# A change to a kernel

A Trainium2 kernel in raw Bass. Each change is traced through the code before it is run; then its result is given, and at the end why.

## The inputs

From the reference program:

~~~python
D_MODEL = 1024
BATCH = 1
SEQ = 512
DEPTH = 2
PLE_DIM = 256
HEAD_DIM = 64
SB_WIDTH = D_MODEL // 4
SB_HEADS = SB_WIDTH // HEAD_DIM
MLA_WIDTH = D_MODEL // 2
MLA_HEADS = MLA_WIDTH // HEAD_DIM
MLA_NOPE_DIM = 64
MLA_ROPE_DIM = 32
MLA_V_DIM = HEAD_DIM
MLA_Q_RANK = 384
MLA_KV_RANK = 256
CONV_WIDTH = D_MODEL // 4
CONV_K = 3
MIX_WIDTH = SB_WIDTH + MLA_WIDTH + CONV_WIDTH
IN_SIZES = (SB_WIDTH, SB_WIDTH, SB_WIDTH,
            MLA_Q_RANK, MLA_KV_RANK, MLA_ROPE_DIM,
            CONV_WIDTH, CONV_WIDTH, CONV_WIDTH)
IN_WIDTH = sum(IN_SIZES)
D_FF = 2816
Q_BLOCK = 128
ROPE_BASE = 10000.0
EPS = 1e-6
NEG_INF = -1e30
DEPTH_2 = 1
POOL_WINDOWS = (2, 4, 8, 16)
POOL_GROUPS = len(POOL_WINDOWS)
POOL_WIDTH = D_MODEL // 2
POOL_GROUP_DIM = POOL_WIDTH // POOL_GROUPS
RNN_WIDTH = D_MODEL
RNN_HEADS = 16
RNN_HEAD_DIM = RNN_WIDTH // RNN_HEADS
RNN_CONV = 4
LRU_C = 8.0
D_FF_2 = 3 * D_MODEL
FFN_CONV = 3
N_BRANCH = 2
RMS_EPS = 1e-6
IN_POOL = POOL_WIDTH
def setup_inputs(seed=0):
    out = dict(first_inputs(seed))
    for name, value in second_inputs(seed + 1).items():
        if name != "x":
            out[name + "_2"] = value
    return out
def setup_inputs(seed=0):
    import zlib
    import numpy as np
    out = dict(_drawn_inputs(seed))
    spreads = {}
    factors = {'g_mla_q': 7.43,
     'g_mla_kv': 4.621,
     'g_ffn2_post': 2.736,
     'g_ple_pre': 3.691,
     'g_mix_post_2': 2.882,
     'pool_scale_2': 3.359,
     'b_rg_gates_2': 50.554,
     'g_ffn_post_2': 3.14,
     'ffn_conv_b_2': 8.0,
     'g_ple_gate_2': 8.0,
     'g_ple_post_2': 6.029,
     'conv_b_2': 3.296}
    for name, (base, spread) in spreads.items():
        noise = np.random.default_rng([zlib.crc32(name.encode()), seed]).standard_normal(out[name].shape)
        drawn = base * np.exp(spread * noise) if base else spread * noise
        out[name] = __import__('jax').numpy.asarray(drawn.astype(out[name].dtype))
    for name, factor in factors.items():
        out[name] = (out[name] * factor).astype(out[name].dtype)
    return out
~~~

## The kernel

This version passes the check below. Parts that the changes do not touch are left out, as marked.

~~~python
from contextlib import ExitStack
import numpy as np
import concourse.bass as bass
from concourse import mybir
F32 = mybir.dt.float32
F32R = mybir.dt.float32r
BF16 = mybir.dt.bfloat16
I32 = mybir.dt.int32
ACT = mybir.ActivationFunctionType
ALU = mybir.AluOpType
AXX = mybir.AxisListType.X
P = 128
T = 512
TC = T // P
D = 1024
DC = D // P
LAYERS = 2
FF = 2816
FF2 = 3072
EPS = 1e-6
NRAW = 2
FIRST = 8
NSPLIT = 4
UNIT = 1024
# ... lines 25 to 27 left out
ROPE = 32
QK = HD + ROPE
# ... lines 30 to 32 left out
POOL_WINDOWS = (2, 4, 8, 16)
NEG_INF = -1e30
ROPE_BASE = 10000.0
# ... lines 36 to 41 stand in the diff
    def done(self, *events):
        self.count += self.step
        for event in events:
            assert self.table.get(event, self.count) == self.count, event
            self.table[event] = self.count
        return self.handle, self.step
    def at(self, *event):
        return self.handle, self.table[event] if self.counted else 1
# ... lines 50 to 68 left out
def layer_of(s):
    return s // 4
class Weights:
    def __init__(self, a):
        self.a, self.units, self.place = a, [], {}
# ... lines 74 to 82 left out
    def add(self, key, *parts):
        self.place[key] = len(self.units)
        self.units.append(parts)
    def rows(self, name, layer, first, k, col, width):
        source = self.a[name][layer, first:first + k * P, col:col + width]
        return source.rearrange("(k p) n -> p k n", p=P), (k, width)
    def heads(self, name, layer, first, width, lo, hi):
        source = self.a[name][layer, first:first + P, :].rearrange("p (h c) -> p h c", c=width)
        return source[:, :, lo:hi], (MLA_HEADS, hi - lo)
    def ffn(self, s):
        l = layer_of(s) if s < 8 else 0
        gate, up, down, width, shift = (
# ... lines 95 to 100 stand in the diff
        for k in range(width // P):
            self.add((s, "down", k), self.rows(down, l, k * P, 1, 0, D))
    def mix(self, s):
        l = layer_of(s)
        for no, (col, width) in enumerate(((512, 512), (1024, 512), (1440, 512), (1952, 256), (0, 512))):
# ... lines 106 to 136 left out
    def first(self, s):
# ... lines 138 to 145 left out
    def tiles(self):
        own = {u: NSPLIT + i for s in range(len(STAGES)) for i, u in enumerate(self.held(s))}
        own.update({u: 2 * NSPLIT + i for s in (4, 8) for i, u in enumerate(self.first(s)[:2])})
        tile, before, last, ring = [], [], {}, 0
        for u in range(len(self.units)):
            t = own.get(u, ring % NSPLIT)
            ring += u not in own
            tile.append(t)
# ... lines 154 to 166 stand in the diff
            assert cursor[0] <= nc.sbuf_usable_end, (cursor[0], nc.sbuf_usable_end)
            return start
        def at(name, shape, dt, offset):
            return nc.alloc_sbuf_tensor_at(name, shape, dt, offset=int(offset))
        def sb(name, shape, dt=F32):
            size = 4
            for n in shape[1:]:
                size *= n
            return at(name, shape, dt, take(size))
        X = sb("X", [P, DC, T])
        halves_at = cursor[0]
        HH = sb("HH", [P, DC, T], F32R)
        HL = sb("HL", [P, DC, T], F32R)
        hid_at = take(96 * KB)
        raw = [sb(f"raw{i}", [P, UNIT]) for i in range(NRAW)]
        WH = [sb(f"WH{i}", [P, UNIT], F32R) for i in range(NSPLIT)]
        WL = [sb(f"WL{i}", [P, UNIT], F32R) for i in range(NSPLIT)]
        R = sb("R", [P, T])
        RP = sb("RP", [P, T])
        g_at = cursor[0]
        G = [sb(f"G{i}", [P, T]) for i in range(2)]
        U = [sb(f"U{i}", [P, T]) for i in range(2)]
# ... lines 189 to 195 left out
        first_gains = sb("first_gains", [P, DC])
        eps = sb("eps", [P, 1])
        tiny = sb("tiny", [P, 1])
        first_means = sb("first_means", [P, 16])
# ... lines 200 to 205 stand in the diff
        ntri = consts[:, 3 * P:4 * P]
        mask01 = consts[:, 4 * P:5 * P]
# ... lines 208 to 213 left out
        sinT = at("sinT", [P, T], F32, rope_at + 2 * KB)
        def hid_tile(name, shape, kb, dt=F32):
# ... lines 216 to 223 stand in the diff
        QM = hid_tile("QM", [P, MLA_HEADS, T], 12)
        KM = hid_tile("KM", [P, MLA_HEADS, T], 28)
# ... lines 226 to 243 left out
        PTOK = hid_tile("PTOK", [P, 2, T], 44)
# ... lines 245 to 249 left out
        SQC = hid_tile("SQC", [P, 4, HALF], 44)
        E = hid_tile("E", [P, DC, T], 28)
        SQY = [hid_tile(f"SQY{i}", [P, HALF], 24 + i) for i in range(2)]
# ... lines 253 to 256 left out
        TOTAL_Y = [U[0][:, h * HALF:(h + 1) * HALF] for h in range(2)]
# ... lines 258 to 274 left out
        pw = at("pw", [P, TC, P], F32, rope_at)
        lam = at("lam", [P, 3, 8], F32, rope_at + 2 * KB)
# ... lines 277 to 283 stand in the diff
        act = sem("s_scalar")
        vec = sem("s_vector")
        pool = sem("s_gpsimd")
        params_in = sem("s_params", 16)
        gains_in = sem("s_first_gains", 16)
        consts_in = sem("s_consts", 16)
        first_gate_in = [sem(f"s_first_gate{i}", 16) for i in range(5)]
        x_in = [sem(f"s_x_chunk{i}", 16) for i in range(DC)]
        x_second_in = sem("s_x_second_halves", 16)
        pos_in = sem("s_positions", 16)
        tokens_in = sem("s_tokens", 16)
        rope_in = sem("s_rope", 16)
        small_in = sem("s_small", 16)
# ... lines 297 to 302 stand in the diff
        first_row = 0
        for name, k in layer_rows:
# ... lines 305 to 307 left out
        for part in second_rows:
# ... lines 309 to 316 left out
        def pre_gain(s, n):
            if s == 0:
                return first_gains[:, n:n + 1]
            if s > 7:
                return gain(("g_mix_pre", "g_ffn_pre", "g_ple_gate")[s - 8], s, n)
            return gain(("g_ffn1_pre", "g_mix_pre", "g_ffn2_pre", "g_ple_pre")[s % 4], s, n)
# ... lines 323 to 330 left out
        def part(h):
            return slice(h * HALF, (h + 1) * HALF)
# ... lines 333 to 343 left out
        y_place = {q: i for i, q in enumerate(y_order)}
        def y_at(s, h, n):
# ... lines 346 to 352 stand in the diff
                e.wait_ge(*pe.at("unit", W[s, "down", (11, 5, 9, 13)[tile_of[u] - NSPLIT]]))
            elif s is not None and STAGES[s] == "mix":
                e.wait_ge(*pe.at("unit", W[s, "out", 0]))
            elif u in first_units[4] + first_units[8] and tile_of[u] >= 2 * NSPLIT:
                e.wait_ge(*pe.at("unit", W[3 if u in first_units[4] else 7, "proj", 1]))
            elif before_in_tile[u] is not None:
# ... lines 359 to 365 stand in the diff
            n = W.size(u)
            e.wait_ge(*high.at(u))
            e.tensor_tensor(WL[tile_of[u]][:, 0:n], raw[raw_of(u)][:, 0:n], WH[tile_of[u]][:, 0:n].bitcast(F32),
                            ALU.subtract).then_inc(*low.done((u,)))
# ... lines 370 to 374 left out
        MIX_AHEAD = {s: [W[s, "in", no, kp] for no in range(1, 5) for kp in range(4)] +
# ... lines 376 to 379 left out
        STEPS = MLA_HEADS // 2 * TC
# ... lines 381 to 388 left out
        def value_bank(t):
            return (2, 3, 6, 7)[t]
# ... lines 391 to 409 stand in the diff
            if u == 0:
                for j in range(2):
                    e.dma_start(tile[:, j:j + 1, :], source[:, j:j + 1, :]).then_inc(*first_gate_in[j].done((0, j)))
                    e.dma_start(X[:, j, part(0)], a["x"][j][:, part(0)]).then_inc(*x_in[j].done(("x", 0, j)))
                e.dma_start(X[:, 0:2, part(1)], a["x"][0:2, :, part(1)].rearrange("c p t -> p c t")).then_inc(
                    *x_second_in.done(("x", 1)))
            else:
                e.dma_start(tile, source).then_inc(*first_gate_in[u + 1].done((u,)))
                for n in (2 * u, 2 * u + 1):
                    e.dma_start(X[:, n, :], a["x"][n]).then_inc(*x_in[n].done(("x", n)))
        def sync_between(e, u):
            if u == 4:
# ... lines 422 to 428 stand in the diff
                    e.wait_ge(*vec.at("k_rope", s))
                    e.wait_ge(*vec.at("v_turned", s, 1))
                    e.dma_start(KM[rows32, :, :], KR[rows32, :].unsqueeze(1).to_broadcast([ROPE, MLA_HEADS, T])
# ... lines 432 to 464 left out
        def trio(e, o, wh, wl, ah, al, start, stop, skip=False):
            e.matmul(o, wh, ah, start=start, stop=False, skip_group_check=skip)
            e.matmul(o, wl, ah, start=False, stop=False, skip_group_check=skip)
            return e.matmul(o, wh, al, start=False, stop=stop, skip_group_check=skip)
        def high_of(u):
            return WH[tile_of[u]]
        def low_of(u):
            return WL[tile_of[u]]
# ... lines 473 to 516 left out
        def tensor_group(e, s, name, units, cols, banks, free, after={}, early=None):
# ... lines 518 to 540 left out
            def chunk(u, i, j, columns):
                kc, c = 2 * u + j, cols(i, j)
                return trio(e, ps[i][:, columns], high_of(u)[:, c], low_of(u)[:, c], HH[:, kc, columns],
                            HL[:, kc, columns], kc == 0 and i in (1, 3), kc == DC - 1)
# ... lines 545 to 565 left out
        def tensor_first_group(e, s, name, cols, free):
            units = first_units[s]
# ... lines 568 to 591 left out
        def group_banks(g):
            return range(4) if g % 2 == 0 else range(4, DC)
        def second_free(s):
            if STAGES[s] == "ple":
                return [[act.at("y_scale", s, 1)], [vec.at("gated", s, 1, 5)], [vec.at("gated", s, 1, 6)]]
            return [[act.at("y_scale", s, 1)], [y_at(s, 1, 5)], [y_at(s, 1, 6)]]
# ... lines 598 to 601 left out
        def tensor_first_rows(e, units, operand, ready, free, banks=range(DC)):
# ... lines 603 to 631 left out
        def tensor_last_rows(e, s, units, operand, ready, free, banks=range(DC)):
# ... lines 633 to 635 left out
            for h in range(2):
                order = ([(k, b) for k in held for b in range(4)] + [(k, b) for b in range(4, DC) for k in held]
                         if h == 0 else [(k, b) for b in range(DC) for k in held])
                for k, b in order:
                    u = units[k]
                    if h == 0 and b == 0:
                        e.wait_ge(*low.at(u))
                        for wait in ready(k):
                            e.wait_ge(*wait)
# ... lines 645 to 650 left out
                    events = ([("y", s, h, b)] if k == nk - 1 else []) + ([("unit", u)] if h and b == DC - 1 else [])
                    if events:
                        last.then_inc(*pe.done(*events))
                    if h and b == 2 and k == nk - 1:
# ... lines 655 to 660 stand in the diff
                first = (i % 2) * 512 + j * 256 + (i // 2) * P
                return slice(first, first + P)
# ... lines 663 to 676 stand in the diff
            return PTH2 if s == LAST else PTH
        def token_low(s):
            return PTL2 if s == LAST else PTL
        def tensor_embeddings(e, s, c, first_bank, free):
            u = W[s, "proj", c]
            e.wait_ge(*low.at(u))
            e.wait_ge(*vec.at("tokens_low", s))
            for i in range(4):
                b = first_bank + i
                for wait in free[i]:
                    e.wait_ge(*wait)
# ... lines 688 to 701 left out
            tensor_group(e, s, "gate", [W[s, "gate", 0, kp] for kp in range(4)], wide, range(4),
                         [[act.at("embedding", s, b)] for b in range(4)], {(3, 1, 0): both_squares})
        def tensor_ple(e, s):
            tensor_first_gates(e, s)
            units = [W[s, "gate", 1, kp] for kp in range(4)]
            def products(h, i, kp, squares=False):
# ... lines 708 to 731 left out
        def tensor_last(e, s):
            tensor_first_gates(e, s)
            units = [W[s, "gate", 1, kp] for kp in range(4)]
            for i in range(4):
                b = 4 + i
                e.wait_ge(*{6: act.at("embedding_scale"), 7: act.at("x_scale", s)}.get(b, act.at("embedding", s, b)))
                for h, columns in enumerate(LAST_COLUMNS if i == 3 else (slice(0, T),)):
                    if h:
                        e.wait_ge(*vec.at("gated", s, 3))
                    target = ps[3 if h else b][:, columns]
# ... lines 742 to 756 left out
        def tensor_mix(e, s):
# ... lines 758 to 761 left out
            def keys_rope():
                e.wait_ge(*vec.at("rope_weights", s, DC - 1))
                e.wait_ge(*act.at("x_scale", s))
                for kc in range(DC):
                    rows = slice(kc % 4 * ROPE, kc % 4 * ROPE + ROPE)
# ... lines 767 to 987 left out
        def tensor_mix2(e, s):
# ... lines 989 to 1023 left out
            units = [W[s, "pool_out", k] for k in range(4)]
# ... lines 1025 to 1038 left out
                        [[vec.at("pool_gated", s, b)] for b in range(DC)])
            tensor_last_rows(e, s, [W[s, "o", k] for k in range(8)],
                        lambda k: (HH[:, k, :], HL[:, k, :]), lambda k: [vec.at("merged_low", s, k)],
# ... lines 1042 to 1049 stand in the diff
            e.wait_ge(*pe.at("x_squares", s))
            inverse_root(e, R[:], ps[7][:], D, "x_scale", s)
        def scalar_x_sum_high(e, s):
            e.wait_ge(*vec.at("x_sum", s))
# ... lines 1054 to 1060 stand in the diff
                target = SQC[:, n - 4, :]
            elif n:
                i = y_place[s, h, n]
                target = SQY[i % 2][:]
                if STAGES[s] == "ple" and n < 6:
                    e.wait_ge(*vec.at("y_sum", s, 1, 3))
                elif i >= 2:
                    e.wait_ge(*vec.at("y_sum", *y_order[i - 2]))
            e.activation(target, source, ACT.Square).then_inc(*act.done(("y_square", s, h, n)))
        def scalar_products(e, s, h, n):
            e.wait_ge(*pe.at("y", s, h, n))
            scalar_y_square(e, s, h, n, ps[n][:, part(h)])
            e.activation(Y[:, n, part(h)], ps[n][:, part(h)], ACT.Copy, scale=post_gain(s, n)).then_inc(*act.done(
# ... lines 1074 to 1170 left out
        def scalar_first_high(e, u, c, *event):
            e.activation(WH[tile_of[u]][:, c], raw[raw_of(u)][:, c], ACT.Copy).then_inc(*high.done(event))
        def scalar_first_input(e, n, columns, *halves):
            e.activation(HH[:, n, columns], X[:, n, columns], ACT.Copy, scale=pre_gain(0, n)).then_inc(*act.done(
                *[("h_high", 0, h, n) for h in halves]))
        def scalar_masks(e):
            e.wait_ge(*consts_in.at("consts"))
            e.wait_ge(*pe.at("warm"))
            for i, c0 in enumerate((0, 5 * P, 6 * P)):
                e.activation(masks[:, i, :], consts[:, c0:c0 + P], ACT.Copy).then_inc(*act.done(("masks", i)))
            e.wait_ge(*act.at("masks", 2))
            e.activation(round_ones[:], ones, ACT.Copy).then_inc(*act.done(("round_ones",)))
        def scalar_tables(e):
# ... lines 1184 to 1190 stand in the diff
                ahead = ([W[s, "gu", g + 1, kp] for kp in range(4)] if g < n_groups - 1 else
                         [W[s, "down", k] for k in range(4)])
                if g == 1 and s in (2, 6):
                    scalar_tokens(e, s + 1, PTOK)
# ... lines 1195 to 1219 left out
        def scalar_tokens(e, s, tokens):
            e.wait_ge(*tokens_in.at("tokens", s))
            if s == LAST:
                e.wait_ge(*pe.at("unit", W[s - 1, "down", 15]))
            e.activation(token_high(s)[:], tokens[:], ACT.Copy).then_inc(*act.done(("tokens_high", s)))
# ... lines 1225 to 1227 left out
        def scalar_ple(e, s):
            units = first_units[s + 1]
# ... lines 1230 to 1293 left out
        def scalar_mix(e, s):
            ahead = list(MIX_AHEAD[s])
# ... lines 1296 to 1583 left out
        def vector_tables(e):
            e.wait_ge(*pos_in.at("positions"))
            e.tensor_copy(ang[:], posi[:]).then_inc(*vec.done(("angle", 0)))
            e.wait_ge(*consts_in.at("consts"))
            e.wait_ge(*vec.at("angle", 0))
            e.tensor_scalar(ang[:], ang[:], inv, None, ALU.mult).then_inc(*vec.done(("angle",)))
            for name, t, quarter in (("sin", sinT, 0.0), ("cos", cosT, 0.25)):
                e.wait_ge(*(vec.at("angle") if name == "sin" else vec.at("sin")))
                e.tensor_scalar(turns[:], ang[:], 1.0 / TWO_PI, quarter, ALU.mult, ALU.add).then_inc(*vec.done((name, 0)))
                e.wait_ge(*vec.at(name, 0))
                e.tensor_scalar(turns[:], turns[:], MAGIC, MAGIC, ALU.add, ALU.subtract).then_inc(*vec.done((name, 1)))
                e.wait_ge(*vec.at(name, 1))
                stt(e, t[:], turns[:], -C1, ang[:], ALU.mult, ALU.add).then_inc(*vec.done((name, 2)))
                for i, c in enumerate((-C2, -C3)):
                    e.wait_ge(*vec.at(name, 2 + i))
                    stt(e, t[:], turns[:], c, t[:], ALU.mult, ALU.add).then_inc(*vec.done((name, 3 + i)))
                e.wait_ge(*vec.at(name, 4))
                e.tensor_scalar(t[:], t[:], quarter * TWO_PI, 3.1415925, ALU.add, ALU.min).then_inc(*vec.done((name, 5)))
                e.wait_ge(*vec.at(name, 5))
                e.tensor_scalar(t[:], t[:], -3.1415925, None, ALU.max).then_inc(*vec.done((name,)))
# ... lines 1604 to 1610 left out
        def vector_x_sum(e, s, h, m):
# ... lines 1612 to 1617 left out
            if m == 3 and h == 1:
                for half in range(2):
                    e.wait_ge(*vec.at("x_pairs", s, half, 3))
                e.tensor_tensor(TZ[:, :, part(0)], TZ[:, :, part(0)], TZ[:, :, part(1)], ALU.add).then_inc(*vec.done(
                    ("x_sum", s)))
        def vector_x_sum_low(e, s):
            e.wait_ge(*act.at("x_sum_high", s))
            e.tensor_tensor(two(XSL), TZ[:, :, part(0)], two(XSH).bitcast(F32), ALU.subtract).then_inc(*vec.done(
                ("x_sum_low", s)))
# ... lines 1627 to 1635 stand in the diff
            if STAGES[s] == "ple":
                for n in (2 * m, 2 * m + 1):
                    e.wait_ge(*vec.at("y", s, h, n))
                    y = Y[:, n, part(h)]
# ... lines 1640 to 1661 left out
        def vector_end(e, s):
# ... lines 1663 to 1705 left out
        def vector_tokens(e, s, tokens):
            e.wait_ge(*act.at("tokens_high", s))
            e.tensor_tensor(token_low(s)[:], tokens[:], token_high(s)[:].bitcast(F32), ALU.subtract).then_inc(*vec.done(
# ... lines 1709 to 1715 stand in the diff
                ahead = ([W[s, "gu", g + 1, kp] for kp in range(4)] if g < n_groups - 1 else
                         [W[s, "down", k] for k in range(4)])
# ... lines 1718 to 1723 left out
                if g == 0:
                    e.wait_ge(*act.at("x_scale", s))
# ... lines 1726 to 1756 left out
        def vector_conv_columns(e, s, g):
            taps = par[:, cs["ffn_conv_w_2"]:cs["ffn_conv_w_2"] + 72].rearrange("p (k c) -> p k c", k=3)
            bias = cs["ffn_conv_b_2"] + 2 * g
# ... lines 1760 to 1777 left out
        def vector_ple(e, s):
            units = first_units[s + 1]
# ... lines 1780 to 2329 left out
        def gpsimd_mix2(e, s):
            for g in range(4):
                width = POOL_WINDOWS[g]
# ... lines 2333 to 2336 left out
                while step < width:
                    dst = U[side]
# ... lines 2339 to 2356 left out
        def _(e):
            sync_program(e)
        @block.scalar
        def _(e):
            scalar_program(e)
        @block.vector
        def _(e):
            vector_program(e)
        @block.gpsimd
        def _(e):
            gpsimd_program(e)
        @block.tensor
        def _(e):
# ... lines 2370 to 2401 left out
def layout(inputs):
# ... lines 2403 to 2408 left out
    rows = [v[name][l].reshape(k, P) for l in range(LAYERS) for name, k in layer]
# ... lines 2410 to 2412 left out
    v["params"] = np.ascontiguousarray(np.concatenate(rows).T)
    v["constants"] = constant_table()
    return v
# ... lines 2416 to 2422 stand in the diff
        aps[name] = nc.dram_tensor(f"in_{name}", v.shape, mybir.dt.from_np(v.dtype), kind="ExternalInput").ap()
    out = nc.dram_tensor("out_x", (DC, P, T), F32, kind="ExternalOutput").ap()
# ... lines 2425 to 2427 left out
~~~

## The check

Each version is built for the chip and then run in the instruction-level simulator with its race detector on. The run must end, and the outputs must be finite and agree with the reference within bounds. A version can fail by a data race, a semaphore race, a deadlock, NaN or inf, wrong values, a read of memory that it has not written, or a refusal by the build. The simulator fills memory that was never written with NaN and refuses most reads of bytes that still belong to an earlier tile. The race detector takes semaphore waits and drains, with what follows from them, as order. Queue order serves between TensorE's matmuls and transposes, except in the row-tile case below; on another engine it does not order a compute instruction's write after an earlier compute instruction's read, whatever the distance. It also counts as data races, when nothing orders them, two engines on one PSUM bank and 32-partition quadrant, reads included; two matmuls from different row tiles of one tiling mode into one bank and quadrant; and two Pool instructions in which different Q7 cores both read or both write the same 16 partitions, the cores being counted from each operand's start partition. A wait on an engine's compute instruction covers its earlier compute instructions. Most reads of SBUF or PSUM bytes last written under another tensor's name are refused, padding included.

## Change 1, to the kernel above

~~~diff
--- before.py
+++ after.py
@@ -36,6 +36,13 @@
 CONSTS = 8 * P + 1 + 16 + 64
 KB = 1024
 HALF = T // 2
+SEVEN = (0, 2, 4, 6)
+SEVEN_GROUPS = range(2, 10)
+PHASES = 7
+EXTRA = 4
+QUARTERS = ((0, 0), (0, 1), (1, 1), (1, 0))
+SPLIT_OF = ((0, 0), (0, 0), (0, 0), (1, 0), (0, 1), (1, 1), (0, 0))
+FREED = ((0, 1), (1, 1), (1, 0), (0, 0))
 class Signal:
     def __init__(self, handle, step=1):
         self.handle, self.step, self.count, self.table, self.counted = handle, step, 0, {}, False
@@ -95,6 +102,10 @@
             ("w_up_2", "w_up_2", "w_down_2", FF2, FF2) if s > 8 else
             ("w1_gate", "w1_up", "w1_down", FF, 0) if s % 4 == 0 else ("w2_gate", "w2_up", "w2_down", FF, 0))
         for g in range(width // 256):
+            if s in SEVEN and g in SEVEN_GROUPS:
+                for ph in range(PHASES):
+                    self.add((s, "seven", g, ph))
+                continue
             for kp in range(4):
                 self.add((s, "gu", g, kp), self.rows(gate, l, kp * 256, 2, g * 256, 256),
                          self.rows(up, l, kp * 256, 2, g * 256 + shift, 256))
@@ -154,13 +165,51 @@
             before.append(last.get(t))
             last[t] = u
         return tile, before
+    def quarter(self, s, g, q):
+        parts = []
+        for name in (("w1_gate", "w1_up") if s % 4 == 0 else ("w2_gate", "w2_up")):
+            rows = self.a[name][layer_of(s), :, g * 256 + q[1] * P:g * 256 + (q[1] + 1) * P]
+            parts.append((rows.rearrange("(k j p) n -> p k j n", j=2, p=P)[:, :, q[0], :], (4, P)))
+        return parts
+    def loads(self):
+        names = {u: key for key, u in self.place.items()}
+        order, slot_of, held_by, turn, queue = [], {}, {}, 0, []
+        def load(key, parts, slot, stage=None):
+            order.append((key, parts, slot, held_by.get(slot), stage))
+            slot_of[key], held_by[slot] = slot, key
+        for u, parts in enumerate(self.units):
+            name = names[u]
+            s = name[0]
+            if name[1] == "seven":
+                if name[3]:
+                    continue
+                first = name[2] == SEVEN_GROUPS[0]
+                if first:
+                    queue = [NRAW + FIRST + EXTRA - 1, turn, 1 - turn, *range(NRAW + FIRST, NRAW + FIRST + EXTRA - 1)]
+                    untouched = set(queue[3:])
+                for q in QUARTERS:
+                    slot = queue.pop(0)
+                    load((s, name[2], q), self.quarter(s, name[2], q), slot, s if slot in untouched else None)
+                    untouched.discard(slot)
+                queue += [slot_of[s, name[2], q] for q in FREED]
+            elif s in SEVEN and name[1] == "gu" and name[2] > SEVEN_GROUPS[-1]:
+                slot = queue.pop(0)
+                load(u, parts, slot)
+                queue.append(slot)
+                turn = min(range(NRAW), key=queue.index)
+            elif u < FIRST:
+                load(u, parts, NRAW + u)
+            else:
+                load(u, parts, turn)
+                turn = 1 - turn
+        return order, slot_of
     def size(self, u):
-        return sum(shape[0] * shape[1] for _, shape in self.units[u])
+        return sum(shape[0] * shape[1] for _, shape in self.units[u]) or UNIT
 def build_program(nc, a, out):
     with ExitStack() as ctx:
         def sem(name, step=1):
             return Signal(ctx.enter_context(nc.semaphore(name)), step)
-        cursor = [16 * KB + 128]
+        cursor = [KB + 128]
         def take(size):
             start = cursor[0]
             cursor[0] += (size + 31) // 32 * 32
@@ -200,6 +249,11 @@
         stats = sb("stats", [P, 12])
         masks = sb("masks", [P, 3, P], BF16)
         fw_cols = sb("fw_cols", [P, 4, 2])
+        spare_raw = sb("spare_raw", [P, UNIT])
+        P1C = sb("P1C", [P, 2, HALF])
+        Q5C = sb("Q5C", [P, 2, HALF])
+        VE = sb("VE", [P, T])
+        C = at("C", [P, 2, 2, 2, HALF], F32, g_at)
         ident = consts[:, 0:P]
         ones = consts[:, P:2 * P]
         nones = consts[:, 2 * P:3 * P]
@@ -216,8 +270,16 @@
             return at(name, shape, dt, hid_at + kb * KB)
         HIDH = hid_tile("HIDH", [P, 24, T], 0, F32R)
         HIDL = hid_tile("HIDL", [P, 24, T], 48, F32R)
+        HIDF = hid_tile("HIDF", [P, 22, T], 0)
+        HIDL_LOW = hid_tile("HIDL_LOW", [P, 22, T], 0, F32R)
+        HIDH_HIGH = hid_tile("HIDH_HIGH", [P, 22, T], 48, F32R)
+        HF = hid_tile("HF", [P, DC, T], 8)
+        SH = hid_tile("SH", [P, 4, 4, HALF], 48, F32R)
+        SF = hid_tile("SF", [P, 4, 4, HALF], 64)
+        SL = hid_tile("SL", [P, 4, 4, HALF], 64, F32R)
         Y = hid_tile("Y", [P, DC, T], 0)
         raw += [hid_tile(f"first_raw{i}", [P, UNIT], 28 + 4 * i) for i in range(FIRST)]
+        raw += [hid_tile(f"extra_raw{i}", [P, UNIT], 80 + 4 * i) for i in range(EXTRA - 1)] + [spare_raw]
         QS = hid_tile("QS", [P, 2, T], 0)
         KS = hid_tile("KS", [P, 2, T], 4)
         VS = hid_tile("VS", [P, TC, 256], 8)
@@ -277,7 +339,7 @@
         CG = [at(f"CG{j}", [P, T], F32, rope_at + 2 * KB * j) for j in range(2)]
         banks = ctx.enter_context(nc.psum_tensor("banks", [P, DC, T], F32))
         ps = [banks[:, i, :] for i in range(DC)]
-        landed = [sem(f"s_weights_landed{i}", 16) for i in range(NRAW + FIRST)]
+        landed = [sem(f"s_weights_landed{i}", 16) for i in range(NRAW + FIRST + EXTRA)]
         high = sem("s_weights_high")
         low = sem("s_weights_low")
         pe = sem("s_tensor")
@@ -297,6 +359,8 @@
         stored = sem("s_stored", 16)
         W = Weights(a)
         tile_of, before_in_tile = W.tiles()
+        loads, slot_of = W.loads()
+        product_of = {W[s, "seven", g, ph]: (s, g, ph) for s in SEVEN for g in SEVEN_GROUPS for ph in range(PHASES)}
         first_units = [W.first(s) for s in range(len(STAGES))]
         layer_rows, second_rows = param_rows()
         cp, cs, widths = {}, {}, []
@@ -346,7 +410,23 @@
             return (vec if STAGES[s] == "ple" else act).at("y", s, h, n)
         held_units = [W.held(s) for s in range(len(STAGES))]
         def raw_of(u):
-            return NRAW + u if u < FIRST else u % NRAW
+            if u in product_of:
+                s, g, ph = product_of[u]
+                return slot_of[s, g, SPLIT_OF[ph]]
+            return slot_of[u]
+        def raw_quarter(s, g, q):
+            return raw[slot_of[s, g, q]]
+        def quarter_landed(s, g, q):
+            return landed[slot_of[s, g, q]].at((s, g, q))
+        def slot_free(key):
+            if isinstance(key, int):
+                return low.at(key)
+            s, g, q = key
+            if q == (1, 0):
+                return vec.at("weight_sum", s, g, 6)
+            return low.at(W[s, "seven", g, {(0, 1): 4, (1, 1): 5, (0, 0): 6}[q]])
+        def third(bank):
+            return ps[bank][:].rearrange("p (u c) -> p u c", u=2)
         def tiles_free(e, u):
             s = next((s for s in range(len(STAGES)) if u in held_units[s]), None)
             if s is not None and STAGES[s] == "ffn":
@@ -359,7 +439,11 @@
                 e.wait_ge(*pe.at("unit", before_in_tile[u]))
         def split_high(e, u):
             n = W.size(u)
-            e.wait_ge(*landed[raw_of(u)].at(u))
+            if u not in product_of:
+                e.wait_ge(*landed[raw_of(u)].at(u))
+            else:
+                s, g, ph = product_of[u]
+                e.wait_ge(*(quarter_landed(s, g, SPLIT_OF[ph]) if ph in (0, 3, 5) else vec.at("weight_sum", s, g, ph)))
             tiles_free(e, u)
             e.activation(WH[tile_of[u]][:, 0:n], raw[raw_of(u)][:, 0:n], ACT.Copy).then_inc(*high.done((u,)))
         def split_low(e, u):
@@ -391,19 +475,21 @@
         def sb_weights(p):
             return SW if p else SW_FIRST[:, :, 2:2 + TC, :]
         def sync_program(e):
-            for u, parts in enumerate(W.units):
-                sync_between(e, u)
-                if u >= FIRST + NRAW:
-                    e.wait_ge(*low.at(u - NRAW))
-                start = 0
+            for key, parts, slot, earlier, stage in loads:
+                sync_between(e, key)
+                if stage is not None:
+                    e.wait_ge(*pe.at("gate_up0", stage, 3))
+                elif earlier is not None:
+                    e.wait_ge(*slot_free(earlier))
+                start, size = 0, sum(shape[0] * shape[1] for _, shape in parts)
                 for source, (k, width) in parts:
-                    tile = raw[raw_of(u)][:, start:start + k * width]
+                    tile = raw[slot][:, start:start + k * width]
                     tile = tile.rearrange("p (k n) -> p k n", k=k)
-                    if u in first_units[0] and start == 0:
-                        sync_first_gate(e, u, tile, source)
+                    if key in first_units[0] and start == 0:
+                        sync_first_gate(e, key, tile, source)
                     else:
-                        e.dma_start(tile, source).then_inc(*landed[raw_of(u)].done(
-                            (u,) if start + k * width == W.size(u) else (u, start)))
+                        e.dma_start(tile, source).then_inc(*landed[slot].done(
+                            (key,) if start + k * width == size else (key, start)))
                     start += k * width
             sync_store(e)
         def sync_first_gate(e, u, tile, source):
@@ -422,7 +508,7 @@
                 e.dma_start(par[:], a["params"]).then_inc(*params_in.done(("params",)))
                 e.dma_start(consts[:], a["constants"]).then_inc(*consts_in.done(("consts",)))
             if u == W[0, "down", 6]:
-                e.wait_ge(*vec.at("hidden_low", 0, FF // P - 1))
+                e.wait_ge(*vec.at("hidden", 0, FF // P - 1))
                 e.dma_start(posi[:], a["positions"].to_broadcast([P, T])).then_inc(*pos_in.done(("positions",)))
             for s in (1, 5):
                 if u == W[s, "key"]:
@@ -655,6 +741,36 @@
                         tensor_first_squares(e, s)
         def wide(i, j):
             return slice(j * 512 + i * P, j * 512 + i * P + P)
+        def group_free(s, g):
+            if s in SEVEN and g in SEVEN_GROUPS:
+                return [[act.at("c21", s, g)], [vec.at("c11", s, g)], [vec.at("c12", s, g)],
+                        [vec.at("evacuated", s, g % 2, 3)]]
+            return [[vec.at("evacuated", s, g, i)] for i in range(4)]
+        def tensor_seven(e, s, g):
+            x, y, z = group_banks(g)[:3]
+            x_free, y_free, z_free, _ = group_free(s, g - 2)
+            def chunk(j, t):
+                return lambda kp: (HH[:, 2 * kp + j, part(t)], HL[:, 2 * kp + j, part(t)])
+            def summed(i):
+                return lambda kp: (SH[:, i, kp, :], SL[:, i, kp, :])
+            products = ((x, True, chunk(0, 0), x_free),
+                        (z, True, summed(0), [*z_free, vec.at("input_low", s, 0)]),
+                        (x, False, summed(1), [act.at("p1", s, g), vec.at("input_low", s, 1)]),
+                        (y, True, chunk(1, 0), y_free),
+                        (x, False, summed(2), [act.at("u2", s, g), vec.at("input_low", s, 2)]),
+                        (z, False, summed(3), [act.at("q5", s, g), vec.at("input_low", s, 3)]),
+                        (x, False, chunk(1, 1), [act.at("u3", s, g)]))
+            for ph, (bank, opens, operand, waits) in enumerate(products):
+                u = W[s, "seven", g, ph]
+                e.wait_ge(*low.at(u))
+                for wait in waits:
+                    e.wait_ge(*wait)
+                for up in range(2):
+                    for kp in range(4):
+                        c = slice(up * T + kp * P, up * T + (kp + 1) * P)
+                        last = trio(e, ps[bank][:, part(up)], high_of(u)[:, c], low_of(u)[:, c], *operand(kp),
+                                    opens and up == kp == 0, kp == 3, not (opens and up == 0))
+                last.then_inc(*pe.done(("seven", s, g, ph), ("unit", u)))
         def tensor_ffn(e, s):
             n_groups = groups(s)
             def cols(i, j):
@@ -663,14 +779,21 @@
             tensor_first_group(e, s, "gate_up0", cols, rows_free(s - 1) if s else [[]] * 4)
             for g in range(1, n_groups):
                 if g > 1:
-                    free = [[vec.at("evacuated", s, g - 2, i)] for i in range(4)]
+                    free = group_free(s, g - 2)
                 else:
-                    free = second_free(s - 1) + [[act.at("x_scale", s)]] if s else [[], [], [], [act.at("x_scale", s)]]
+                    free = (second_free(s - 1) if s else [[], [], []]) + [[act.at("x_scale", s)]]
+                    if s in SEVEN:
+                        free[3].append(vec.at("variance", s))
+                if s in SEVEN and g in SEVEN_GROUPS:
+                    tensor_seven(e, s, g)
+                    continue
                 tensor_group(e, s, f"gate_up{g}", [W[s, "gu", g, kp] for kp in range(4)], cols, group_banks(g), free,
                              early=(lambda: tensor_x_squares(e, s)) if g == 1 else None)
             tensor_last_rows(e, s, [W[s, "down", k] for k in range(2 * n_groups)],
-                             lambda k: (HIDH[:, k, :], HIDL[:, k, :]), lambda k: [vec.at("hidden_low", s, k)],
-                             [[vec.at("evacuated", s, n_groups - (1 if b in group_banks(n_groups - 1) else 2), b % 4)]
+                             lambda k: ((HIDH_HIGH if s in SEVEN else HIDH)[:, k, :],
+                                        (HIDL_LOW if s in SEVEN else HIDL)[:, k, :]),
+                             lambda k: [vec.at("hidden_low", s, k)],
+                             [group_free(s, n_groups - (1 if b in group_banks(n_groups - 1) else 2))[b % 4]
                               for b in range(DC)],
                              [*group_banks(n_groups), *group_banks(n_groups - 1)])
         def token_high(s):
@@ -1042,8 +1165,11 @@
                         [[vec.at("lru_gated", s, b)] for b in range(DC)])
         def ln_exp_table(e):
             e.preload_act_table_set("natural_log_exp_and_others")
-        def inverse_root(e, dst, source, width, *event):
-            e.activation(dst, source, ACT.Ln, bias=eps[:, 0:1], scale=1.0 / width).then_inc(*act.done((*event, "ln")))
+        def inverse_root(e, dst, source, width, *event, floor=True):
+            if floor:
+                e.activation(dst, source, ACT.Ln, bias=eps[:, 0:1], scale=1.0 / width).then_inc(*act.done((*event, "ln")))
+            else:
+                e.activation(dst, source, ACT.Ln, scale=1.0 / width).then_inc(*act.done((*event, "ln")))
             e.wait_ge(*act.at(*event, "ln"))
             e.activation(dst, dst, ACT.Exp, scale=-0.5).then_inc(*act.done(event))
         def scalar_x_scale(e, s):
@@ -1054,7 +1180,7 @@
             e.activation(two(XSH), TZ[:, :, part(0)], ACT.Copy).then_inc(*act.done(("x_sum_high", s)))
         def scalar_y_scale(e, s, h, bank):
             e.wait_ge(*pe.at("y_squares", s, h))
-            inverse_root(e, RP[:, part(h)], ps[bank][:, part(0)], D, "y_scale", s, h)
+            inverse_root(e, RP[:, part(h)], ps[bank][:, part(0)], D, "y_scale", s, h, floor=s not in SEVEN)
         def scalar_y_square(e, s, h, n, source):
             target = TOTAL_Y[h]
             if STAGES[s] == "ple" and h and n > 3:
@@ -1184,7 +1310,102 @@
             for name, table in (("sin", sinT), ("cos", cosT)):
                 e.wait_ge(*vec.at(name))
                 e.activation(table[:], table[:], ACT.Sin).then_inc(*act.done((name,)))
+        def after_seven(s, g, i):
+            return W[s, "seven", g + 1, i] if g < SEVEN_GROUPS[-1] else W[s, "gu", g + 1, i]
+        def scalar_sums(e, s):
+            e.wait_ge(*vec.at("x", s, 1, 3) if s else vec.at("h_low", 0, 1, 7))
+            for n in range(DC):
+                e.activation(HF[:, n, :], X[:, n, :], ACT.Copy, scale=pre_gain(s, n)).then_inc(*act.done(
+                    ("h_full", s, n)))
+        def scalar_sum_high(e, s, i):
+            e.wait_ge(*vec.at("input_sum", s, i))
+            if s == 0 and i == 0:
+                e.wait_ge(*low.at(FIRST - 1))
+            e.activation(SH[:, i, :, :], SF[:, i, :, :], ACT.Copy).then_inc(*act.done(("input_high", s, i)))
+        def scalar_copy(e, s, g, name, ph, bank, target, *waits):
+            e.wait_ge(*pe.at("seven", s, g, ph))
+            for wait in waits:
+                e.wait_ge(*wait)
+            e.activation(target, third(bank), ACT.Copy).then_inc(*act.done((name, s, g)))
+        def scalar_silu(e, s, g, j):
+            e.wait_ge(*vec.at("evacuated", s, g, 2 * j))
+            e.activation(G[j][:], G[j][:], ACT.Silu).then_inc(*act.done(("gate", s, g, j)))
+        def scalar_silu_half(e, s, g, t):
+            e.wait_ge(*vec.at("gate_scaled", s, g, t))
+            e.activation(C[:, 0, t, :, :], C[:, 0, t, :, :], ACT.Silu).then_inc(*act.done(("gate_half", s, g, t)))
+        def scalar_hidden_high(e, s, k):
+            e.wait_ge(*vec.at("hidden", s, k))
+            if k == 0:
+                e.wait_ge(*pe.at("seven", s, SEVEN_GROUPS[-1], 5))
+            if k == 16:
+                e.wait_ge(*low.at(W[s, "gu", SEVEN_GROUPS[-1] + 1, 3]))
+            e.activation(HIDH_HIGH[:, k, :], HIDF[:, k, :], ACT.Copy).then_inc(*act.done(("hidden_high", s, k)))
+        def scalar_c21(e, s, g):
+            scalar_copy(e, s, g, "c21", 6, group_banks(g)[0], C[:, :, 1, 0, :])
+        def scalar_seven(e, s):
+            ahead = [W[s, "gu", 1, kp] for kp in range(4)]
+            last = SEVEN_GROUPS[-1]
+            split_high(e, ahead[0])
+            scalar_x_sum_high(e, s)
+            split_high(e, ahead[1])
+            scalar_sums(e, s)
+            scalar_x_scale(e, s)
+            split_high(e, ahead[2])
+            split_high(e, ahead[3])
+            if s in (2, 6):
+                scalar_tokens(e, s + 1, PTOK)
+            scalar_silu(e, s, 0, 0)
+            scalar_silu(e, s, 0, 1)
+            scalar_sum_high(e, s, 0)
+            scalar_sum_high(e, s, 1)
+            for i in range(3):
+                split_high(e, after_seven(s, 1, i))
+                if i < 2:
+                    scalar_sum_high(e, s, 2 + i)
+            for g in SEVEN_GROUPS:
+                x, y, z = group_banks(g)[:3]
+                first = g == SEVEN_GROUPS[0]
+                if not first:
+                    scalar_c21(e, s, g - 1)
+                split_high(e, W[s, "seven", g, 3])
+                if first:
+                    scalar_silu(e, s, 1, 0)
+                    scalar_silu(e, s, 1, 1)
+                else:
+                    scalar_silu_half(e, s, g - 1, 1)
+                scalar_copy(e, s, g, "p1", 0, x, P1C[:], *([] if first else [vec.at("c11", s, g - 1)]))
+                split_high(e, W[s, "seven", g, 4])
+                scalar_copy(e, s, g, "q5", 1, z, Q5C[:], *([] if first else [vec.at("c22", s, g - 1)]))
+                split_high(e, W[s, "seven", g, 5])
+                scalar_copy(e, s, g, "u2", 2, x, C[:, :, 0, 1, :],
+                            vec.at("hidden", s, 3) if first else vec.at("hidden_half", s, g - 1, 0))
+                split_high(e, W[s, "seven", g, 6])
+                split_high(e, after_seven(s, g, 0))
+                scalar_copy(e, s, g, "u3", 4, x, C[:, :, 1, 1, :],
+                            vec.at("hidden", s, 3) if first else vec.at("hidden_half", s, g - 1, 1))
+                split_high(e, after_seven(s, g, 1))
+                split_high(e, after_seven(s, g, 2))
+                scalar_silu_half(e, s, g, 0)
+            scalar_c21(e, s, last)
+            split_high(e, W[s, "gu", last + 1, 3])
+            scalar_silu_half(e, s, last, 1)
+            for k in range(4):
+                for i in range(3):
+                    scalar_hidden_high(e, s, 3 * k + i)
+                split_high(e, W[s, "down", k])
+            scalar_silu(e, s, last + 1, 0)
+            scalar_silu(e, s, last + 1, 1)
+            for k in range(4, FF // P):
+                split_high(e, W[s, "down", k])
+                if 8 + k < FF // P:
+                    scalar_hidden_high(e, s, 8 + k)
+                if s == 0 and k == 10:
+                    scalar_tables(e)
+            scalar_end(e, s)
         def scalar_ffn(e, s):
+            if s in SEVEN:
+                scalar_seven(e, s)
+                return
             n_groups = groups(s)
             second = s > 8
             for g in range(n_groups):
@@ -1627,9 +1848,12 @@
         def vector_y_sum(e, s, h, n):
             e.wait_ge(*act.at("y_square", s, h, n))
             if n > 1:
-                e.wait_ge(*vec.at("y_sum", s, h, n - 1))
+                e.wait_ge(*(vec.at("y_floor", s, h) if n == 2 and s in SEVEN else vec.at("y_sum", s, h, n - 1)))
             e.tensor_tensor(TOTAL_Y[h], TOTAL_Y[h], SQY[y_place[s, h, n] % 2][:], ALU.add).then_inc(*vec.done(
                 ("y_sum", s, h, n)))
+            if n == 1 and s in SEVEN:
+                e.wait_ge(*vec.at("y_sum", s, h, 1))
+                e.tensor_tensor(TOTAL_Y[h], TOTAL_Y[h], VE[:, part(h)], ALU.add).then_inc(*vec.done(("y_floor", s, h)))
         def vector_x(e, s, h, m, then=None):
             if m == 0:
                 e.wait_ge(*act.at("y_scale", s, h))
@@ -1709,7 +1933,146 @@
                 ("tokens_low", s)))
         def scaled(e, o, bank, s, *event):
             return e.tensor_tensor(o, ps[bank][:], R[:], ALU.mult).then_inc(*vec.done(event))
+        def vector_variance(e, s):
+            e.wait_ge(*pe.at("x_squares", s))
+            e.tensor_scalar(VE[:], ps[7][:], EPS / P, EPS * EPS * D / P, ALU.mult, ALU.add).then_inc(*vec.done(
+                ("variance", s)))
+        def vector_sums(e, s):
+            def quarter(t, j):
+                return HF[:, j:DC:2, part(t)]
+            def put(i, one, other, op):
+                e.tensor_tensor(SF[:, i, :, :], one, other, op).then_inc(*vec.done(("input_sum", s, i)))
+            e.wait_ge(*act.at("h_full", s, DC - 1))
+            put(0, quarter(1, 0), quarter(1, 1), ALU.subtract)
+            put(2, quarter(0, 0), quarter(1, 0), ALU.subtract)
+            e.wait_ge(*vec.at("input_sum", s, 0))
+            put(1, SF[:, 0, :, :], quarter(0, 0), ALU.subtract)
+            e.wait_ge(*vec.at("input_sum", s, 1))
+            if s == 4:
+                e.wait_ge(*pe.at("unit", first_units[4][0]))
+            put(3, quarter(0, 1), SF[:, 1, :, :], ALU.add)
+        def vector_sum_low(e, s, i):
+            e.wait_ge(*act.at("input_high", s, i))
+            e.tensor_tensor(SL[:, i, :, :], SF[:, i, :, :], SH[:, i, :, :].bitcast(F32), ALU.subtract).then_inc(
+                *vec.done(("input_low", s, i)))
+        def vector_weight_sum(e, s, g, ph):
+            if g > SEVEN_GROUPS[-1]:
+                return
+            into, other = {1: ((0, 0), (0, 1)), 2: ((0, 0), (1, 1)), 4: ((0, 1), (1, 1)), 6: ((0, 0), (1, 0))}[ph]
+            e.wait_ge(*quarter_landed(s, g, other))
+            target = raw_quarter(s, g, into)
+            e.tensor_tensor(target[:], target[:], raw_quarter(s, g, other)[:], ALU.add).then_inc(*vec.done(
+                ("weight_sum", s, g, ph)))
+        def vector_gate_scale(e, s, g, j):
+            e.wait_ge(*pe.at(f"gate_up{g}", s, 2 * j))
+            scaled(e, G[j][:], group_banks(g)[2 * j], s, "evacuated", s, g, 2 * j)
+        def vector_hidden(e, s, g, j):
+            e.wait_ge(*act.at("gate", s, g, j))
+            e.wait_ge(*pe.at(f"gate_up{g}", s, 2 * j + 1))
+            e.tensor_tensor(HIDF[:, 2 * g + j, :], G[j][:], ps[group_banks(g)[2 * j + 1]][:], ALU.mult).then_inc(
+                *vec.done(("evacuated", s, g, 2 * j + 1), ("hidden", s, 2 * g + j)))
+        def vector_c11(e, s, g):
+            e.wait_ge(*act.at("p1", s, g))
+            e.wait_ge(*pe.at("seven", s, g, 3))
+            e.tensor_tensor(C[:, :, 0, 0, :], P1C[:], third(group_banks(g)[1]), ALU.add).then_inc(*vec.done(
+                ("c11", s, g)))
+        def vector_c22(e, s, g):
+            e.wait_ge(*act.at("u3", s, g))
+            e.tensor_tensor(C[:, :, 1, 1, :], Q5C[:], C[:, :, 1, 1, :], ALU.subtract).then_inc(*vec.done(("c22", s, g)))
+        def vector_c12(e, s, g):
+            e.wait_ge(*act.at("u2", s, g))
+            e.wait_ge(*pe.at("seven", s, g, 5))
+            e.tensor_tensor(C[:, :, 0, 1, :], third(group_banks(g)[2]), C[:, :, 0, 1, :], ALU.subtract).then_inc(
+                *vec.done(("c12", s, g)))
+        def vector_half_scale(e, s, g, t):
+            if t:
+                e.wait_ge(*act.at("c21", s, g))
+                e.wait_ge(*vec.at("c22", s, g))
+            else:
+                e.wait_ge(*vec.at("c11", s, g))
+                e.wait_ge(*vec.at("c12", s, g))
+            e.tensor_tensor(C[:, 0, t, :, :], C[:, 0, t, :, :], R[:, part(t)].unsqueeze(1).to_broadcast([P, 2, HALF]),
+                            ALU.mult).then_inc(*vec.done(("gate_scaled", s, g, t)))
+        def vector_half_hidden(e, s, g, t):
+            e.wait_ge(*act.at("gate_half", s, g, t))
+            e.tensor_tensor(HIDF[:, 2 * g:2 * g + 2, part(t)], C[:, 0, t, :, :], C[:, 1, t, :, :], ALU.mult).then_inc(
+                *vec.done(("hidden_half", s, g, t), *([("hidden", s, 2 * g), ("hidden", s, 2 * g + 1)] if t else [])))
+        def vector_hidden_low(e, s, k):
+            e.wait_ge(*act.at("hidden_high", s, k))
+            e.tensor_tensor(HIDL_LOW[:, k, :], HIDF[:, k, :], HIDH_HIGH[:, k, :].bitcast(F32), ALU.subtract).then_inc(
+                *vec.done(("hidden_low", s, k)))
+        def vector_seven(e, s):
+            ahead = [W[s, "gu", 1, kp] for kp in range(4)]
+            last = SEVEN_GROUPS[-1]
+            split_low(e, ahead[0])
+            vector_x_sum_low(e, s)
+            split_low(e, ahead[1])
+            vector_sums(e, s)
+            vector_variance(e, s)
+            split_low(e, ahead[2])
+            e.wait_ge(*act.at("x_scale", s))
+            vector_gate_scale(e, s, 0, 0)
+            vector_gate_scale(e, s, 0, 1)
+            split_low(e, ahead[3])
+            if s in (2, 6):
+                vector_tokens(e, s + 1, PTOK)
+            vector_hidden(e, s, 0, 0)
+            vector_hidden(e, s, 0, 1)
+            vector_sum_low(e, s, 0)
+            vector_sum_low(e, s, 1)
+            for i in range(3):
+                split_low(e, after_seven(s, 1, i))
+                if i < 2:
+                    vector_weight_sum(e, s, 2, i + 1)
+                    vector_sum_low(e, s, 2 + i)
+            for g in SEVEN_GROUPS:
+                vector_weight_sum(e, s, g, 4)
+                if g == SEVEN_GROUPS[0]:
+                    vector_gate_scale(e, s, 1, 0)
+                    vector_gate_scale(e, s, 1, 1)
+                    split_low(e, W[s, "seven", g, 3])
+                    vector_hidden(e, s, 1, 0)
+                    vector_hidden(e, s, 1, 1)
+                else:
+                    vector_half_scale(e, s, g - 1, 1)
+                    split_low(e, W[s, "seven", g, 3])
+                    vector_half_hidden(e, s, g - 1, 1)
+                split_low(e, W[s, "seven", g, 4])
+                split_low(e, W[s, "seven", g, 5])
+                vector_weight_sum(e, s, g, 6)
+                split_low(e, W[s, "seven", g, 6])
+                vector_c11(e, s, g)
+                split_low(e, after_seven(s, g, 0))
+                vector_weight_sum(e, s, g + 1, 1)
+                split_low(e, after_seven(s, g, 1))
+                vector_c22(e, s, g)
+                vector_weight_sum(e, s, g + 1, 2)
+                vector_c12(e, s, g)
+                vector_half_scale(e, s, g, 0)
+                split_low(e, after_seven(s, g, 2))
+                vector_half_hidden(e, s, g, 0)
+            vector_half_scale(e, s, last, 1)
+            split_low(e, W[s, "gu", last + 1, 3])
+            vector_half_hidden(e, s, last, 1)
+            for k in range(4):
+                for i in range(3):
+                    vector_hidden_low(e, s, 3 * k + i)
+                split_low(e, W[s, "down", k])
+            for j in range(2):
+                vector_gate_scale(e, s, last + 1, j)
+            for j in range(2):
+                vector_hidden(e, s, last + 1, j)
+            for k in range(4, FF // P):
+                split_low(e, W[s, "down", k])
+                if 8 + k < FF // P:
+                    vector_hidden_low(e, s, 8 + k)
+                if s == 0 and k == 10:
+                    vector_tables(e)
+            vector_end(e, s)
         def vector_ffn(e, s):
+            if s in SEVEN:
+                vector_seven(e, s)
+                return
             n_groups = groups(s)
             second = s > 8
             for g in range(n_groups):
@@ -2416,7 +2779,7 @@
 def kernel(**inputs):
     import concourse.bacc as bacc
     from concourse.bass_utils import run_bass_kernel_spmd
-    nc = bacc.Bacc("TRN2", target_bir_lowering=False, num_devices=1)
+    nc = bacc.Bacc("TRN2", target_bir_lowering=False, num_devices=1, dynamic_dma_scratch_size=KB)
     arrays, aps = {}, {}
     for name, v in layout(inputs).items():
         arrays[f"in_{name}"] = v
~~~

### Trace

1. The diff, hunk by hunk.
 - Constants: seven-product groups 2..9 in stages 0, 2, 4, 6.
 - `ffn`: placeholder units `(s,"seven",g,ph)`.
 - `quarter`, `loads`, `size`: a load order with slots 0..13; `cursor` starts at 1 KiB+128.
 - New SBUF: `spare_raw`, `P1C`, `Q5C`, `VE`; `C` over G/U; `HIDF`, `HF`, `SH`, `SF`, `SL`, `HIDL_LOW`, `HIDH_HIGH` and extra raws in the hid area.
 - `landed` grows to 14 semaphores; `raw_of`, `slot_free`, `split_high` and `sync_program` use slots.
 - The position load waits on `hidden`.
 - TensorE: `group_free`, `tensor_seven`, an extra `variance` wait, new down operands.
 - ScalarE: `inverse_root` gains `floor`; `scalar_seven` and helpers.
 - VectorE: `y_floor`, `vector_variance`, `vector_seven` and helpers.
 - `kernel`: DMA scratch of 1 KiB.

2. Space. The cursor falls by 15 KiB while `spare_raw` 4, `P1C` 2, `Q5C` 2 and `VE` 2 add 10 KiB. `C` is 2·2·2·256·4 = 8 KiB, exactly G0, G1, U0, U1. The scratch size is lowered to the matching 1 KiB. This closes.

3. Algebra. Write A[j][o] for weight quarters and B[j][t] for inputs. The sums are S0=B01−B11, S1=S0−B00, S2=B00−B01, S3=B10+S1. Bank x holds P1=A00·B00, then adds (A00+A01+A11)·S1 (`u2`), then (A01+A11)·S2 (`u3`), then (all four weights)·B11 (`c21`). Collecting `u3`: A00(B01−B11)−A01·B11−A11·B11. So `c21` = A00·B01+A10·B11, correct. `q5`=(A00+A01)·S0, and `q5−u3` = A01·B01+A11·B11, correct. z−`u2` = A01·B00+A11·B10, correct. `c11`=P1+A10·B10. All four are right.

4. PSUM flags. `opens and up == kp == 0` starts once per bank, in phases 0, 1 and 3. The `up`=1 half meets cleared bits and overwrites; later phases add. The Trainium skill's PSUM page states this for a zero region of a bank. Do copies and later products collide in a bank? Phase 2 waits `p1`, phase 4 `u2`, phase 6 `u3`, phase 5 `q5`: closed.

5. The norm. `up` is no longer multiplied by R, so y is scaled by 1/R, and eps must become eps/R². `VE` per partition is ps7·EPS/P + EPS²·D/P; summed over 128 partitions and divided by D it gives EPS(ps7/D+EPS) = EPS/R². Correct.

6. Weight slots. `vector_weight_sum` phase 1 writes (0,0) in place. It needs phase 0's split to have finished reading it: `split_low(after_seven(...,0))` is issued before it on the same engine and waits for the high split. Is the vector's own read of that slot ordered before the overwrite? For g=2, the neighbours between `split_low(seven 2,0)` and `vector_weight_sum(2,1)` are a landing wait for (0,1). Queue order alone does not order a write after a read on this engine under the stated check, so an earlier wait must cover it. That load's predecessor is a turn slot, freed by `low.at` of an earlier unit than the phase 0 split, so the landing need not cover it. The quarters at g=2 load into spare, turn, 1−turn and an extra slot; (0,1) in `turn` waits `low` of the unit before the last two ordinary ones. Thus the printed waits leave `split_low`'s read of (0,0) against the in-place write without a wait, a possible race. The write's own read of the target does not order it.

7. Bank 7 in the variance step. `scalar_x_scale` is `e.wait_ge(*pe.at("x_squares", s))`, then Ln reading `ps[7][:]`. `vector_variance` is `e.wait_ge(*pe.at("x_squares", s))`, then `e.tensor_scalar(VE[:], ps[7][:], ...)`. Both read all 128 partitions of bank 7. Is there an order between them?
 - Scalar queue: `split_high(ahead[1])`, `scalar_sums`, `scalar_x_scale`. The waits before Ln concern landing, `tiles_free`, x or `h_low`, and x_squares; none names the variance.
 - Vector queue: `split_low(ahead[1])`, `vector_sums`, `vector_variance`, `split_low(ahead[2])`, and only then `e.wait_ge(*act.at("x_scale", s))`. Before the variance the last scalar event waited for is `("h_full", s, DC - 1)`, which precedes Ln.
 - TensorE's `free[3]` waits for both `x_scale` and `variance`, which protects the later overwrite, not the two readers from each other.
 So both are released by one TensorE increment. The PSUM page states that ScalarE-read with VectorE-read in one bank and quadrant collides, and the check counts reads. The pair is unordered in stages 0, 2, 4 and 6.

8. Could something fail before stage 0 reaches this? x_squares comes from group 1's `early`, needing `x_sum_low`, which the vector queue issues before its sums, as the scalar queue does `x_sum_high`. No cycle appears: `vector_sums` needs `h_full`, and scalar's `scalar_sums` needs only `h_low` for s=0. HF at 8–24 KiB misses first raws at 28–60 KiB. `SH` slice 0 at 48 KiB waits `low.at(FIRST - 1)`.

9. `C` over G/U. Group 2's `c11` overwrites G0 after `vector_hidden(1,0)`: `split_low(seven 2,6)` waits a high split that waited `weight_sum` 6, issued after both hiddens, so it is covered. At the end, G1 is rewritten for group 10: the load of `down` 2 waits `low` of `down` 0, issued after the last half-hidden, and `split_low(down 2)` precedes the rewrite. Closed. `u2` and `u3` wait for `hidden` or `hidden_half`.

10. In-place low parts. `HIDL_LOW[:,k]` overwrites `HIDF[:,k]` after `hidden_high`. High part k=0 waits for phase 5 of group 9, the last SH user; k=16 at 80 KiB waits for the last extra-raw split. Names are read as written. Closed.

11. Weighing. The arithmetic, space and aliasing hold. Step 7 is independent of values: two engines reading PSUM bank 7 with no order, on every schedule, first in stage 0. Step 6 is a second, less certain race of the same kind. The forecast is a data race reported on bank 7 between ScalarE's Ln and VectorE's variance read.

Verdict before the run: it fails with a data race (chance of passing: 10 in 100).

### Result

The version failed with a data race.

~~~text
PsumBankConflict: PSUM bank conflict (core 0): DVE READ(banks) and the earlier Activation READ(banks) both use PSUM bank 7, partitions 0-31, and nothing orders them: the earlier instruction is Activation instruction #44 and engine DVE is only synchronized with Activation instructions through #43.
Prior Instruction I-1543 : ACT Activation wait:S[s_tensor]>=9 out=[dt.float32@R_62_set:[[512, 128], [1, 512]]] in=[dt.float32@banks_set+3584:[[4096, 128], [1, 512]], dt.float32@eps_73_set:[[1, 128], [1, 1]], 0.0009765625, 0] func=ActivationFunctionType.Ln  update:S[s_scalar]++1
Current Instruction I-6234 : DVE TensorScalarPtr wait:S[s_tensor]>=9 out=[dt.float32@VE_82_set:[[512, 128], [1, 512]]] in=[dt.float32@banks_set+3584:[[4096, 128], [1, 512]], 0.0000000078125, 0.000000000008] op0=AluOpType.mult reverse0=False op1=AluOpType.add reverse1=False apply_transpose=False is_tensor_scalar_addr=False is_scalar_tensor_tensor=False is_tensor_tensor_scan=False negate_second_output=False  update:S[s_vector]++1
~~~

## Trying a fix

Step 7 found it: `vector_variance` (I-6234) and the `Ln` of `scalar_x_scale` (I-1543) both wait `s_tensor` >= 9 and read bank 7; DVE knows Activation only through #43, not #44. The variance needs an `ln` wait. Step 6's unwaited in-place sums are mended too.

~~~diff
--- before.py
+++ after.py
@@ -1936,4 +1936,5 @@
         def vector_variance(e, s):
             e.wait_ge(*pe.at("x_squares", s))
+            e.wait_ge(*act.at("x_scale", s, "ln"))
             e.tensor_scalar(VE[:], ps[7][:], EPS / P, EPS * EPS * D / P, ALU.mult, ALU.add).then_inc(*vec.done(
                 ("variance", s)))
@@ -1961,4 +1962,6 @@
             into, other = {1: ((0, 0), (0, 1)), 2: ((0, 0), (1, 1)), 4: ((0, 1), (1, 1)), 6: ((0, 0), (1, 0))}[ph]
             e.wait_ge(*quarter_landed(s, g, other))
+            if ph < 3:
+                e.wait_ge(*low.at(W[s, "seven", g, ph - 1]))
             target = raw_quarter(s, g, into)
             e.tensor_tensor(target[:], target[:], raw_quarter(s, g, other)[:], ALU.add).then_inc(*vec.done(
~~~

The variance now reads bank 7 after the `Ln`, which needs only vector work issued earlier, so no cycle arises. The `low` waits in phases 1 and 2 name splits already issued on the same queue; phases 4 and 6 are covered through `weight_sum` 4 and the high split of phase 4. No count or space changes. A fault further on, hidden by the early stop, or a value bound is the remaining risk. Chance of passing: 80 in 100.

The patched version passed the check.

The run confirms that the patched version passes; it was not run on a chip. The `ln` wait cures the bank 7 fault; the kept `x_squares` wait is redundant, since `Ln` already waited for it. The `low` waits give the order that the check's rule asks of a VectorE write after an earlier VectorE read. The forecast's cover for phase 4 is wrong: its sum writes (0,1), last read by VectorE in `weight_sum` 1, for which phase 1's high split waits.

## Why change 1 failed

The deciding rule, stated by the check and by the PSUM page of the Trainium skill, is that two engines on one bank and quadrant need an order, reads included. Before the change the printed lines gave the square sum in that bank the ScalarE reader only. The page measured a ScalarE read with a VectorE read there as a collision with an error and wrong data, so a chip run would be harmed where the two overlap.

The trace in hindsight. The forecast was right, and step 7 decided it: same pair, same bank, no wait between.

Step 6 is false where it says (0,1) "waits `low` of the unit before the last two ordinary ones". `turn` then points at the older of those two, gate/up unit (1, 2). In stage 0 the 8 units of groups 0 and 1 sit in slots 2 to 9, so slot `turn` has no earlier holder and the load has no such wait.

Its "possible race" on the phase 1 weight sum had no printed covering wait. The failing message does not name it, and the patched version puts a `low` wait there together with the cure of bank 7.

To carry over. When a change adds a second engine's read of a PSUM bank and quadrant, check that waits order the two reads, directly or through other engines, because a shared wait on the producing matmul alone leaves them unordered and reads against reads collide.
